# A change to a kernel

A Trainium2 kernel in raw Bass. Each change is traced through the code before it is run; then its result is given, and at the end why.

## The inputs

From the reference program:

~~~python
D_MODEL = 1024
BATCH = 1
SEQ = 256
DEPTH = 1
CHUNK = 64
N_MEM = 256
EPS = 1e-6
NEG_INF = -1e30
N_NORMS = 6
BRANCH_DIM = D_MODEL // 2
N_BRANCH = 3
HEAD_DIM = 64
A_Q_HEADS = BRANCH_DIM // HEAD_DIM
A_KV_HEADS = 2
A_GROUP = A_Q_HEADS // A_KV_HEADS
A_Q_DIM = A_Q_HEADS * HEAD_DIM
A_KV_DIM = A_KV_HEADS * HEAD_DIM
WINDOW = 128
WINDOW_CHUNKS = WINDOW // CHUNK
ATT_BLOCK = 128
SGU_CHUNK = 128
SGU_GROUPS = 4
SGU_DIM = BRANCH_DIM
SGU_GROUP_DIM = SGU_DIM // SGU_GROUPS
POOL_WINDOWS = (2, 4, 8, 16)
POOL_GROUPS = 4
POOL_DIM = BRANCH_DIM
POOL_GROUP_DIM = POOL_DIM // POOL_GROUPS
IN_SIZES = (A_Q_DIM, A_KV_DIM, A_KV_DIM, SGU_DIM, SGU_DIM, POOL_DIM, N_BRANCH * D_MODEL)
IN_DIM = A_Q_DIM + 2 * A_KV_DIM + 2 * SGU_DIM + POOL_DIM + N_BRANCH * D_MODEL
MEM_HEADS = 4
MEM_HEAD_DIM = 128
MEM_DIM = MEM_HEADS * MEM_HEAD_DIM
D_FF = 4 * D_MODEL
DEPTH_2 = 2
N_A = DEPTH_2 // 2
N_B = DEPTH_2 - N_A
N_HEADS = D_MODEL // HEAD_DIM
N_META = 16
BLOCK = 128
CONV_WIDTH = 3
def setup_inputs(seed=0):
    out = dict(first_inputs(seed))
    for name, value in second_inputs(seed + 1).items():
        if name != "x":
            out[name + "_2"] = value
    return out
def setup_inputs(seed=0):
    import zlib
    import numpy as np
    out = dict(_drawn_inputs(seed))
    spreads = {}
    factors = {'attn_sinks': 8.0,
     'norm_mix_g_2': 5.196,
     'norm_ffn_g_2': 4.959,
     'ffn_conv_b_2': 8.0,
     'rw_w1_2': 8.0,
     'rw_w2_2': 8.0,
     'rw_a0_2': 4.356,
     'rw_a1_2': 4.645,
     'rw_a2_2': 4.725,
     'rw_lnx_g_2': 64.0,
     'rw_lnx_b_2': 64.0,
     'kv_norm_g_2': 26.658,
     'final_norm_g_2': 8.082}
    for name, (base, spread) in spreads.items():
        noise = np.random.default_rng([zlib.crc32(name.encode()), seed]).standard_normal(out[name].shape)
        drawn = base * np.exp(spread * noise) if base else spread * noise
        out[name] = __import__('jax').numpy.asarray(drawn.astype(out[name].dtype))
    for name, factor in factors.items():
        out[name] = (out[name] * factor).astype(out[name].dtype)
    return out
~~~

## The kernel

This version passes the check below. Parts that the changes do not touch are left out, as marked.

~~~python
from contextlib import ExitStack
from dataclasses import dataclass
import numpy as np
import concourse.bass as bass
from concourse import mybir
ALU = mybir.AluOpType
ACT = mybir.ActivationFunctionType
F32 = mybir.dt.float32
AX_X = mybir.AxisListType.X
P = 128
D = 1024
KT = D // P
S = 256
# ... lines 14 to 47 left out
CH = 64
LEVELS = (2, 4, 8, 16, 32)
NC = 5
def shape_constants():
    i = np.arange(P)
    r, c = i[:, None], i[None, :]
    h, t = np.arange(P)[:, None] % CH, np.arange(CH)[None, :]
    parts = {
# ... lines 56 to 63 left out
        "pairs": (h // 2 == t // 2) & (h > t),
        "pairs0": (h // 2 == t // 2) & (h > t) & (h < META),
        "ident64": h == t,
        "scan": np.tile(((np.arange(L) != 0) & (np.arange(L) % CH != META)).astype(np.float32), (P, 1)),
# ... lines 68 to 70 left out
    for m in LEVELS:
        parts[f"level{m}"] = (h // (2 * m) == t // (2 * m)) & (h % (2 * m) >= m) & (t % (2 * m) < m)
    parts["centre"] = (r == c) - (r // CH == c // CH) / CH
# ... lines 74 to 108 left out
    def wait(self, eng, name, it=None):
# ... lines 110 to 117 left out
    def wait(self, eng, name, n=1):
        eng.wait_ge(self.sem, self.at[name] + n)
@dataclass
class Seven:
# ... lines 122 to 140 left out
    def pairs(self):
# ... lines 142 to 161 left out
def program(nc, stream, x_t, mem_t, meta_t, cols_d, consts_d, sinks_d, ws_t, b_sp, w_pool,
            w1_d, a1_d, g1_d, w2_d, a2_d, g2_d, out_t):
    with ExitStack() as ctx:
# ... lines 165 to 175 left out
        ps = ctx.enter_context(nc.psum_tensor("ps", [P, 8, 512], F32))
        def const(name, rows=P):
            a, b = CONST_AT[name]
            return consts[0:rows, a:b]
# ... lines 180 to 184 left out
        def over(a, n):
            return a.unsqueeze(1).to_broadcast([P, n, a.shape[1]])
        ident = const("ident")
# ... lines 188 to 284 left out
        for name, y, sums in (("gate", Seven(FIRST["in"] + 18, P, [4], (0, 2), TIGHT, 0, GATES, 0, True), 1),
# ... lines 286 to 298 left out
            n_pairs, n_groups = n_pairs + len(y.pairs()), n_groups + len(y.groups) * len(y.pairs())
            n_sums += sums
        def product_at(y, i, p, more=1):
            bank, at = y.place[p]
            return ps[:, y.banks[y.turn(i)] + bank, at * y.t:(at + more) * y.t]
# ... lines 304 to 342 left out
        gram = [two.take(KT, 2, 2 * CH) for _ in range(NC)]
        low = [two.take(KT, 2, CH) for _ in range(2)]
        uv = [two.take(KT, 2, CH) for _ in range(2)]
        akv = [two.take(KT, CH) for _ in range(2)]
        rhs_ = two.take(KT, CH)
        states = [two.take(KT, CH) for _ in range(2)]
        tmt = [two.take(KT, CH) for _ in range(NC)]
        two.at = lw_at
        tm = [two.take(KT, CH) for _ in range(2)]
        ysb = [two.take(KT, CH) for _ in range(2)]
# ... lines 353 to 391 left out
            XSUM[name], WSUM[name], QUADS[name] = square_x[name == "sb_q"], square_w, square_q
        SRC["gate"] = SRC["upq"] = h.rearrange("p (k b) t -> p k b t", b=2)
        XSUM["upq"] = [arena[:, y1_at + 512 * n:y1_at + 512 * (n + 1)].rearrange("p (k t) -> p k t", k=4)
                      for n in range(4)]
        WSUM["upq"] = [arena[:, a:a + 2048].rearrange("p (n k m) -> p n k m", n=4, k=4)
                      for a in (keys_at + 2048 + S, free_at + 2048)]
        XSUM["gate"] = [merged.rearrange("p n t -> p (n t)")[:, 512 * n:512 * (n + 1)].rearrange(
            "p (k t) -> p k t", k=4) for n in range(4)]
        WSUM["gate"] = [arena[:, a:a + 2048].rearrange("p (n k m) -> p n k m", n=4, k=4)
                        for a in (gates_at + 24 * S + 24 * P, keys_at)]
        QUADS["gate"] = [arena[:, a:a + 1024].rearrange("p (n t) -> p n t", n=8) for a in (lora_at, lora_at + 1024)]
        QUADS["upq"] = [arena[:, a:a + 1024].rearrange("p (n t) -> p n t", n=8) for a in (tmp_at, tmp_at + 1024)]
        assert keys_at + 2048 + S + 2048 <= tmp_at and tmp_at + 2048 <= width and y1_at + 2048 <= keys_at
        def x_quarters(name):
            x, t = SRC[name], SEVEN[name].t
            return x[:, :, 0, 0:t], x[:, :, 0, t:2 * t], x[:, :, 1, 0:t], x[:, :, 1, t:2 * t]
        def x_summed_quarters(name):
            t = [x[:, :, 0:SEVEN[name].t] for x in XSUM[name]]
            return t if len(t) == 4 else (t[0], t[1], x_quarters(name)[1], t[2])
        four = Space(arena, width)
        Q0 = [K0, P, 2 * P]
        ZW = sum(L - q for q in Q0)
        zs, ll, ee = [[four.take(2, ZW) for _ in range(n)] for n in (2, 2, 3)]
        vk2 = four.take(2, 3, P)
        assert four.at <= KT * L * 2 + 4 * L + F2 * L
        ZC = [0, L2, L2 + L - P]
        KW = [P, P, META]
        for name in ("upq", "rw_r", "rw_k", "rw_v", "lora", "exp_kk", "exp_rk", "rw_o", "ffa_up", "ffa_down",
                     "sb_k", "sb_v", "sb_q", "sb_o", "ffb_up", "ffb_down"):
            ev[name] = sem("ev_" + name)
        ld_l = sem("ld_lora")
        mixed, mix_part, gated = sem("mixed"), sem("mixed_slices"), sem("gated")
        lora_mm, head_mm = sem("lora_mm"), sem("head_mm")
        pe2 = Marks(sem("time_mix_pe"), "wa heads_turned g1 kk_sum")
        act2m = Marks(sem("time_mix_act"), "tw heads_kept tg tg1 kk_squared tg1_moved kk_root")
        dve2 = Marks(sem("time_mix_dve"), "wa_summed rk kk_floor kk_inv kkn")
        pool2 = Marks(sem("time_mix_pool"), "heads_scaled wa_scaled")
        y1_sq, hn_raw = sem("y1_squared"), sem("hn_raw")
        y_pe = Steps(sem("y_pe"), "centred_a:4 sum_a:1 spread_a0:1 centred_b:1 spread_a1:1 sum_b:1 spread_a2:1 spread_a3:1 spread_b:1")
        y_act = Steps(sem("y_act"), "squared_a:4 root_a:1 squared_b:1 root_b:1")
        y_dve = Steps(sem("y_dve"), "gated_a:4 var_a:1 inv_a:1 gated_b:1 var_b:1 inv_b:1")
        TA, TB = META + CH * (NC - 2), CH
        PART_A, PART_B = slice(0, TA), slice(TA, L)
        BANK_A, SPREAD_A = (2, 3, 0, 1), (2, 3, 7, 6)
        rkv, y_sq, same_head = en, k2, w2s[:, 0:P]
        head_at = lora_at + KT * (64 + 64 + 160) + 4 * D + 5 * KT * L + KT * NC
        assert head_at + 6 * P <= width
        def head_rows(n, rows=16):
            return slice(32 * (n % 4), 32 * (n % 4) + rows)
        def to_heads(n):
            a = CONST_AT["to_head"][0] + n * 16
            return consts[:, a:a + 32]
        def scaled_heads(n):
            return (arena[:, head_at + n * P:head_at + (n + 1) * P] if n < 6 else rs[:, (n - 6) * P:(n - 5) * P])[0:16, :]
        heads_by_gain = arena[:, tmp_at + KT * P:tmp_at + KT * P + KT * 16].rearrange("p (n h) -> p n h", n=KT)
        HALF = [slice(0, CH), slice(CH, P)]
        def span_of(c):
            t0 = 0 if c == 0 else META + CH * (c - 1)
            return t0, META if c == 0 else CH
        def levels_of(c):
            return LEVELS[:3] if c == 0 else LEVELS
        gram_ready, gram_masked = sem("gram_ready"), sem("gram_masked")
        slope_ready = sem("slope_ready")
        y_ready, y_masked = [sem(f"inv_y{i}") for i in range(2)], [sem(f"inv_y_masked{i}") for i in range(2)]
# ... lines 456 to 461 stand in the diff
        uu_ready, u_lower, u_upper = sem("u_ready"), sem("u_lower"), sem("u_upper")
        p_ready, state_done = sem("state_gain"), sem("state_done")
        o_ready, o_copied = sem("chunk_out"), sem("chunk_out_copied")
        scan_fed = sem("scan_fed")
        decays_summed, decays_up = sem("decays_summed"), sem("decays_up")
        ffc, ffs, ffm = sem("conv_tap"), sem("conv_silu"), sem("conv_product")
        res_sq, res_scaled, sq_added = sem("res_squared"), sem("res_scaled"), sem("squares_added")
        conv_done = sem("conv_summed")
        hq_scaled, final = sem("queries_scaled"), sem("final_slices")
        k_z, k_vt, k_vk, k_abs, k_exp, k_ln, k_zr, k_l1, k_l, k_sfx, k_arg, k_w, k_o, k_od = [
            sem("stick_" + x) for x in ("z vt vk abs exp ln zr l1 l sfx arg w o od").split()]
        def gps(n, w=L):
            return ps[:, n, 0:w]
        def second_sync(sp):
            for i in range(4):
                sp.wait_ge(final, i + 1)
                sp.dma_start(out_t[:, 2 * i:2 * i + 2, :], hf[:, 2 * i:2 * i + 2, META:L]).then_inc(stored, 16)
            sp.wait_ge(stored, 16 * 4)
        def second_tensor(pe, mm, tiles, total):
            def squares_at(i):
                if i < 3:
                    pe.wait_ge(sq_part, i + 1)
                else:
                    pe.wait_ge(sqd, 5)
                for k in (2 * i, 2 * i + 1):
                    last = mm(gps(6), const("mean"), xm[0][:, k, :], k == 0, k == KT - 1)
                return last
            def lora_now_and_back(i):
                for k in (2 * i, 2 * i + 1):
                    mm(gps(4), wa_now[:, k, :], res[:, k, :], k == 0, k == KT - 1)
                    last = mm(gps(5), wa_back[:, k, :], res[:, k, :], k == 0, k == KT - 1)
                return last
            pe.wait_ge(ld_l, 16 * 7)
            pool2.wait(pe, "wa_scaled")
            squares_at(0)
            lora_now_and_back(0)
            for i in range(1, 4):
                last = squares_at(i)
            last.then_inc(summed, 1)
            for i in range(1, 4):
                last = lora_now_and_back(i)
            pe2.reach(last, "wa")
            pe.wait_ge(rooted, 9)
            for n in range(KT):
                last = nc.tensor.transpose(ps[0:16, 6 + n // 4, (n % 4) * P:(n % 4 + 1) * P], heads_by_gain[:, n, :], ident)
            pe2.reach(last, "heads_turned")
            for i in range(4):
                pe.wait_ge(mix_part, i + 1)
                for n in range(4):
                    b = FIRST["rw_r"] + n
                    if i == 0:
                        arrived(pe, b)
                    for k in (2 * i, 2 * i + 1):
                        last = mm(gps(n), ring[:, b % RING, k * P:(k + 1) * P], xm[0][:, k, :], k == 0, k == KT - 1)
                    if i == 3:
                        last.then_inc(used, 1)
            def lora_in(m0, m1, bank):
                for k in range(KT):
                    last = mm(ps[0:m1 - m0, bank, 0:L], g1s[:, k, m0:m1], xm[2][:, k, :], k == 0, k == KT - 1)
                return last
            pe.wait_ge(mixed, 1)
            act2m.wait(pe, "heads_kept")
            lora_in(0, P, 6)
            pe2.reach(lora_in(P, 160, 7), "g1")
# ... lines 526 to 531 left out
            def lora_out(j, bank, freed, w, src, w_b=None, src_b=None):
                n = j % 8
                pe.wait_ge(*freed)
                last = mm(gps(bank), w[:, n * P:(n + 1) * P], src, True, w_b is None)
                if w_b is not None:
                    last = mm(gps(bank), w_b[0:32, n * P:(n + 1) * P], src_b, False, True)
# ... lines 538 to 567 left out
            def spread_kk(n, slot, freed):
                pe.wait_ge(*freed)
                mm(gps(beside(slot)), const("from_head")[head_rows(n), n * P:(n + 1) * P], s16a[head_rows(n), :]
# ... lines 571 to 614 left out
            def total_of(i, bank):
                pe.wait_ge(sq_added, i + 1)
                at = slice(K0 if i >= 2 else 0, L)
                mm(gps(bank, L - at.start), const("mean"), sqb[:, 0, at], True, False)
                pe.wait_ge(res_sq, 8 * i + 8)
                mm(gps(bank, L - at.start), const("mean"), sqb[:, 7, at], False, True).then_inc(summed, 1)
# ... lines 621 to 671 left out
        def seven_products(pe, mm, name, second=None, only=None, within=None):
# ... lines 673 to 677 left out
            for i in y.pairs() if only is None else (only,):
# ... lines 679 to 682 left out
                for g, n in enumerate(y.groups):
# ... lines 684 to 694 left out
                    for p in ORDER:
                        if p in (6, 7, 3):
                            pe.wait_ge(w_summed, done + {6: 2, 7: 3, 3: 4}[p])
                        bank = y.place[p][0]
                        for l in range(n):
                            last = mm(product_at(y, i, p), w_of[p][:, l, :], x_of[p][:, 4 * g + l, :],
                                      g == 0 and l == 0 and p == lead[bank],
                                      g == len(y.groups) - 1 and l == n - 1 and p == end[bank])
                        if g == len(y.groups) - 1 and p in (6, 4, 2):
                            last.then_inc(products, 1)
                    last.then_inc(used, 2)
        def keep_first_product(act, name, i):
            y = SEVEN[name]
            act.wait_ge(products, 3 * y.pair(i) + (3 if y.place[2][0] == y.place[1][0] else 1))
            if y.taken(i) > 0:
                act.wait_ge(ev[name], y.taken(i))
            nc.scalar.copy(QUADS[name][y.turn(i)][:, 0, 0:y.t], product_at(y, i, 1)).then_inc(p1_kept, 1)
        def weight_sums(dve, tt, name, i, g):
            y = SEVEN[name]
            b, done = y.block(i, g), 4 * y.group(i, g)
            a11, a12, a21, a22 = w_quarters(b)
            s1, s2, s3, s4 = [WSUM[name][y.group(i, g) % 2][:, x] for x in range(4)]
            arrived(dve, b)
            arrived(dve, b + 1)
            if y.step == 1 and (b - 4 >= y.block(y.i0) or not y.own):
                dve.wait_ge(used, b - 2)
            elif i >= y.i0 + 2 * y.step:
                dve.wait_ge(used, y.block(i - 2 * y.step + 1))
            tt(s1, a21, a22, ALU.add).then_inc(w_summed, 1)
            dve.wait_ge(w_summed, done + 1)
            tt(s2, s1, a11, ALU.subtract).then_inc(w_summed, 1)
            tt(s3, a11, a21, ALU.subtract).then_inc(w_summed, 1)
            dve.wait_ge(w_summed, done + 2)
            tt(s4, a12, s2, ALU.subtract).then_inc(w_summed, 1)
        def x_sums(link, tt, name, at=slice(None)):
            b11, b12, b21, b22 = [x[:, at, :] for x in x_quarters(name)]
            t1, t2, t3, t4 = [x[:, at, :] for x in x_summed_quarters(name)]
            link(tt(t1, b12, b11, ALU.subtract))
            link(tt(t2, b22, t1, ALU.subtract))
            tt(t3, b22, b12, ALU.subtract)
            tt(t4, b21, t2, ALU.subtract).then_inc(x_summed, 1)
        def seven_vector(dve, tt, name, quads, then=None, ready=1):
            y = SEVEN[name]
            work = [(name, i, g) for i in range(y.i0, y.n) for g in range(len(y.groups))]
            if then:
                work.append((then, SEVEN[then].i0, 0))
            for at, (_, i, g) in enumerate(work):
                if ready <= at + 1 < len(work):
                    weight_sums(dve, tt, *work[at + 1])
                if g == 0 and at and at < len(work) - bool(then):
                    quads(i - 1)
            quads(y.n - 1)
        def chunk_tensor(pe, mm):
            pairs = [(q, p) for q in range(KT) for p in range(2)]
            def toks(c):
                t0 = span_of(c)[0]
                return slice(t0, t0 + CH)
            def grams(c):
                for hq in range(2):
                    if c == 0 and hq == 0:
                        pe.wait_ge(scan_fed, 1)
                    if c:
                        pe.wait_ge(gram_masked, 4 * (c - 1) + 2 * hq + 2)
                    for q in range(4 * hq, 4 * hq + 4):
                        for s in range(2):
                            for p in range(2):
                                last = mm(ps[HALF[p ^ s], 4 + 2 * hq + p, (q % 4) * P:(q % 4 + 1) * P],
# ... lines 762 to 770 stand in the diff
                last.then_inc(slope_ready, 1)
            def flip(c):
                pe.wait_ge(y_masked[c % 2], past(c, 1) + 1)
                for q, p in pairs:
                    r = HALF[p]
                    last = mm(ps[HALF[1 - p], 2 * (c % 2), q * CH:(q + 1) * CH], ysb[c % 2][r, q, :],
                              const("ident64")[r, :])
# ... lines 778 to 794 stand in the diff
                            r = HALF[1 - p]
                            mm(ps[HALF[p], 2 * (c % 2) + 1, q * CH:(q + 1) * CH], tmt[c][r, q, :], ysb[c % 2][r, q, :])
                    for p in range(2):
                        r = HALF[1 - p]
                        last = mm(ps[r, 2 * (c % 2), q * CH:(q + 1) * CH], ysb[c % 2][r, q, :], tmt[c][r, q, :])
                last.then_inc(u_ready[c % 2], 1)
            def turn(c):
                if c == 0:
                    pe.wait_ge(gram_masked, 4 * NC)
                else:
                    pe.wait_ge(akv_copied, c)
                    pe.wait_ge(low_copied, 2 * c)
                if c < NC - 1:
                    for q in range(KT):
                        for s in range(2):
                            for p in range(2):
                                last = mm(ps[HALF[p ^ s], 6 + p, q * CH:(q + 1) * CH], bk[HALF[p], s, q, toks(c)],
                                          const("ident64")[HALF[p], :])
                    last.then_inc(turned, 1)
                if c >= 1:
                    pe.wait_ge(o_copied, c)
                for q, p in pairs:
                    last = mm(ps[HALF[1 - p], 5, q * CH:(q + 1) * CH], vv[HALF[p], q, toks(c)],
                              const("ident64")[HALF[p], :])
                last.then_inc(turned, 1)
            def keys(c):
                pe.wait_ge(v_copied, 2 * c + 2)
                if c < NC - 1:
                    pe.wait_ge(low_copied, 2 * c + 2)
                for q, p in pairs:
                    s_ = HALF[1 - p]
                    last = mm(ps[s_, 6, q * CH:(q + 1) * CH], gram[c][s_, q, p, 0:CH], uv[c % 2][s_, q, p, :])
                last.then_inc(akv_ready, 1)
            def recall(c):
                pe.wait_ge(state_done, c)
                for q, p in pairs:
                    r = HALF[p]
                    last = mm(ps[HALF[1 - p], 4, q * CH:(q + 1) * CH], ar[r, 0, q, toks(c)],
# ... lines 833 to 839 stand in the diff
                    pe.wait_ge(rhs_done, c)
                for q, p in pairs:
                    r = HALF[1 - p]
                    last = mm(ps[HALF[p], 4, q * CH:(q + 1) * CH], tmt[c][r, q, :],
                              (rhs_ if c else akv[0])[r, q, :])
                last.then_inc(uu_ready, 1)
            def gain(c):
                pe.wait_ge(u_lower, c + 1)
                pe.wait_ge(u_upper, c + 1)
                for q, p in pairs:
                    last = mm(ps[HALF[p], 4, q * CH:(q + 1) * CH], low[c % 2][:, q, p, :], uv[c % 2][:, q, p, :])
                last.then_inc(p_ready, 1)
            def answer(c):
                t0, w = span_of(c)
                if c == NC - 1:
                    pe.wait_ge(u_lower, c + 1)
                    pe.wait_ge(u_upper, c + 1)
                if c:
                    pe.wait_ge(v_copied, 2 * c + 2)
                for q in range(KT):
                    for p in range(2):
                        last = mm(ps[HALF[p], 5, q * CH:q * CH + w], uv[c % 2][:, q, p, :],
                                  gram[c][:, q, p, CH:CH + w], True, c == 0)
                    if c:
                        for p in range(2):
                            r = HALF[p]
                            last = mm(ps[r, 5, q * CH:q * CH + w], states[(c - 1) % 2][r, q, :],
                                      ar[r, 1, q, t0:t0 + w], False, True)
                last.then_inc(o_ready, 1)
            def centre_a(i):
                if i == 0:
                    pe.wait_ge(o_copied, NC - 1)
                mm(ps[:, BANK_A[i], 0:2 * TA], const("centre"), r_y[:, 2 * i:2 * i + 2, PART_A]).then_inc(y_pe.sem, 1)
            def spread_a(i):
                for n in (2 * i, 2 * i + 1):
                    last = mm(ps[:, SPREAD_A[i], (n % 2) * TA:(n % 2 + 1) * TA], scaled_heads(n), s16a[0:16, PART_A])
                last.then_inc(y_pe.sem, 1)
            grams(0)
            slope(0)
            slope(1)
            grams(1)
            flip(0)
            flip(1)
            for m in LEVELS[:3]:
                grow_y(0, m)
                grow_y(1, m)
                grams(LEVELS.index(m) + 2)
                grow_u(0, m)
                grow_u(1, m)
            slope(2)
            grow_y(1, 16)
            turn(0)
            flip(2)
            grow_u(1, 16)
            grow_y(2, 2)
            grow_y(1, 32)
            keys(0)
            grow_u(2, 2)
            grow_u(1, 32)
            slope(3)
            grow_y(2, 4)
            solve(0)
            flip(3)
            grow_u(2, 4)
            grow_y(2, 8)
            grow_y(3, 2)
            gain(0)
            answer(0)
            grow_u(2, 8)
            grow_u(3, 2)
            turn(1)
            grow_y(2, 16)
            grow_y(3, 4)
            keys(1)
            recall(1)
            grow_u(2, 16)
            grow_u(3, 4)
            grow_y(2, 32)
            grow_y(3, 8)
            solve(1)
            grow_u(2, 32)
            grow_u(3, 8)
            slope(4)
            gain(1)
            answer(1)
            grow_y(3, 16)
            turn(2)
            flip(4)
            grow_u(3, 16)
            grow_y(4, 2)
            grow_y(3, 32)
            keys(2)
            recall(2)
            grow_u(4, 2)
            grow_u(3, 32)
            grow_y(4, 4)
            solve(2)
            grow_u(4, 4)
            grow_y(4, 8)
            gain(2)
            answer(2)
            grow_u(4, 8)
            turn(3)
            grow_y(4, 16)
            keys(3)
            recall(3)
            grow_u(4, 16)
            solve(3)
            grow_y(4, 32)
            gain(3)
            answer(3)
            grow_u(4, 32)
# ... lines 952 to 958 stand in the diff
            recall(4)
            y_act.wait(pe, "squared_a", 4)
            for n in range(KT):
                last = mm(ps[0:16, 7, 0:TA], const("to_head")[:, n * 16:(n + 1) * 16], y_sq[:, n, PART_A],
                          n == 0, n == KT - 1)
            last.then_inc(y_pe.sem, 1)
            solve(4)
            answer(4)
            y_dve.wait(pe, "inv_a")
            spread_a(0)
            pe.wait_ge(o_copied, NC)
            mm(ps[:, 0, :], const("centre"), r_y[:, :, PART_B]).then_inc(y_pe.sem, 1)
            spread_a(1)
            y_act.wait(pe, "squared_b")
            for n in range(KT):
                last = mm(ps[0:16, 4, 0:TB], const("to_head")[:, n * 16:(n + 1) * 16], y_sq[:, n, PART_B],
                          n == 0, n == KT - 1)
            last.then_inc(y_pe.sem, 1)
            spread_a(2)
            spread_a(3)
        def keep_busy(pe, mm, n):
            for _ in range(n):
                mm(ps[:, 6, L:512], const("ones"), consts[:, 0:512 - L])
        def z_products(pe, mm, u):
            b = u % 2
            if u >= 2:
                pe.wait_ge(k_zr, u - 1)
            for i in range(3):
                for p in range(2):
                    r = slice(64 * p, 64 * p + 64)
                    last = mm(ps[0:KW[i], 2 * b + p, ZC[i]:ZC[i] + L - Q0[i]], kT[r, u, i * P:i * P + KW[i]],
                              compact(qT)[r, u, Q0[i] - K0:L2])
            last.then_inc(k_z, 1)
            if u == 1:
                keep_busy(pe, mm, 10)
            if u >= 1:
                pe.wait_ge(k_vk, u)
            for n in range(3):
                last = nc.tensor.transpose(ps[0:KW[n], 7, n * P:(n + 1) * P], vT[:, u, n * P:n * P + KW[n]], ident)
            last.then_inc(k_vt, 1)
        def stick_tensor(pe, mm, t):
            u, b = t - 1, (t - 1) % 2
            if t == 0:
                z_products(pe, mm, 0)
            if 0 <= u < KT:
                pe.wait_ge(k_l, u + 1)
                if u >= 1:
                    pe.wait_ge(k_arg, u)
                for e in range(2):
                    for i in range(3):
                        last = mm(ps[:, 4 + e, ZC[i]:ZC[i] + L - Q0[i]], const("after")[0:KW[i], :],
                                  ll[b][0:KW[i], e, ZC[i]:ZC[i] + L - Q0[i]], True, i == 2)
                        for j in range(i + 1, 3):
                            w, at = L - Q0[j], ZC[i] + Q0[j] - Q0[i]
                            last = mm(ps[:, 4 + e, at:at + w],
                                      const("ones")[0:KW[j], :], ll[b][0:KW[j], e, ZC[j]:ZC[j] + w], False, j == 2)
                last.then_inc(k_sfx, 1)
            if t + 1 < KT:
                z_products(pe, mm, t + 1)
            if 0 <= u < KT:
                pe.wait_ge(k_vk, u + 1)
                if u == 0:
                    keep_busy(pe, mm, 6)
                if u >= 1:
                    pe.wait_ge(k_od, u)
# ... lines 1024 to 1036 left out
        def second_scalar(act, link, f, root):
# ... lines 1038 to 1055 left out
            def lora_kept(j, bank):
                act.wait_ge(lora_mm, j + 1)
                if j < 16:
                    n = j // 2
                    ins = f((bb if j % 2 else lw)[:, n, :], gps(bank), ACT.Sigmoid, bias=col("a0" if j % 2 else "w0", n))
                else:
                    ins = cp(gg[:, j - 16, :], gps(bank))
# ... lines 1063 to 1131 left out
        def chunk_scalar(act):
            f, cp = nc.scalar.activation, nc.scalar.copy
            def turn(c):
                if c < NC - 1:
# ... lines 1136 to 1138 left out
                    for p in range(2):
# ... lines 1140 to 1142 left out
                        else:
                            ins = f(low[0][:, :, p, :], src, ACT.Copy, scale=const("meta_rows")[:, 0:1])
# ... lines 1145 to 1148 left out
                for p in range(2):
                    s_ = HALF[1 - p]
# ... lines 1151 to 1158 left out
            def upper(c):
                act.wait_ge(uu_ready, c + 1)
                cp(uv[c % 2][HALF[1], :, 1, :], ps[HALF[1], 4, :].rearrange("p (q j) -> p q j", q=KT)
# ... lines 1162 to 1205 left out
        def second_vector(dve, link, v, tt, stt, ts, inverse_root, take):
# ... lines 1207 to 1210 left out
            for i in range(4):
                c = slice(2 * i, 2 * i + 2)
                dve.wait_ge(hn_raw, i + 1)
                link(tt(hn[:, c, :], hn[:, c, :], over(rs[:, 0:L], 2), ALU.mult))
# ... lines 1215 to 1241 left out
            for q in range(KT):
                ins = v.tensor_tensor_scan(cum[:, q, :], const("scan"), lw[:, q, :], 0.0, ALU.mult, ALU.add)
# ... lines 1244 to 1250 left out
            link(tt(same_head, ident, const("centre"), ALU.subtract))
# ... lines 1252 to 1275 left out
            v.tensor_copy(dec, ep[:, :, META - 1:L:CH])
# ... lines 1277 to 1287 left out
            def variance(name, bank, part, t):
                y_pe.wait(dve, "sum_" + name)
                ts(s16a[0:16, part], ps[0:16, bank, 0:t], 1.0 / 64, GN_EPS, ALU.mult, ALU.add).then_inc(y_dve.sem, 1)
# ... lines 1291 to 1358 left out
            def quads_scaled(name, i, dst):
# ... lines 1360 to 1368 left out
                link(tt(uv, two(7), over(u2, 2), ALU.add))
# ... lines 1370 to 1372 left out
                tt(dst, dst, over(rs[:, at], 2), ALU.mult).then_inc(ev[name], 2)
# ... lines 1374 to 1396 left out
            for t in range(KT + 2):
                stick_vector(dve, t, tt, stt, ts, cpv)
            dve.wait_ge(k_od, KT)
            x_sums(link, tt, "sb_o")
            weight_sums(dve, tt, "sb_o", 1, 0)
            add_to_res("sb_o", 2)
            seven_vector(dve, tt, "sb_o", lambda i: quads_to_res("sb_o", i, 2))
            weight_sums(dve, tt, "ffb_up", 1, 0)
            dve.wait_ge(res_scaled, 8 * 3)
            x_sums(link, tt, "ffb_up")
            inverse_root(12, L2)
            ffn_vector(dve, link, tt, stt, "ffb", 1, quads_scaled)
            seven_vector(dve, tt, "ffb_down", lambda i: quads_to_res("ffb_down", i, 3), ready=2)
            inverse_root(13, L2)
            dve.wait_ge(res_scaled, 8 * 4)
            for i in range(4):
                part = hf[:, 2 * i:2 * i + 2, META:L]
                tt(part, part, over(rs[:, META - K0:L2], 2), ALU.mult).then_inc(final, 1)
        def ffn_vector(dve, link, tt, stt, name, layer, quads_scaled):
            b = FIRST[name + "_up"]
            width = L - tokens(name).start
            uu, cu, act2 = uu_of[name], cu_of[name], act2_of[name]
            wc = COLS["conv_w"] + layer * 3 * 2 * F2
            dve.sem_inc(ffm, 2)
            up, down = name + "_up", name + "_down"
            for m in range(F2):
                if m % 2:
                    quads_scaled(up, m, uu[:, (2 * m) % 4:(2 * m) % 4 + 2, :])
                    if m + 2 < F2:
                        weight_sums(dve, tt, up, m + 2, 0)
                else:
                    for s in (2 * m, 2 * m + 1):
                        dve.wait_ge(used, b + s + 1)
                        tt(uu[:, s % 4, :], gps(3 + 4 * (s % 2), width), rs[:, 0:width], ALU.mult).then_inc(ev[up], 1)
                if m >= F2 - 2:
                    weight_sums(dve, tt, down, 0, m - F2 + 2)
                for s in (2 * m, 2 * m + 1):
                    dve.wait_ge(ffc, layer * 2 * F2 + s + 1)
                    for back, tap in ((1, 1), (2, 0)):
                        at = wc + tap * 2 * F2 + s
                        c = cu[:, s % 4, back:width]
                        ins = stt(out=c, in0=uu[:, s % 4, 0:width - back], scalar=cols[:, at:at + 1], in1=c, op0=ALU.mult,
                                  op1=ALU.add)
                        if back == 1:
                            link(ins)
                        else:
                            ins.then_inc(conv_done, 1)
                dve.wait_ge(conv_done, layer * 2 * F2 + 2 * m + 2)
                dve.wait_ge(ffs, layer * F2 + m + 1)
                tt(act2[:, m, :], cu[:, (2 * m) % 4, :], cu[:, (2 * m + 1) % 4, :], ALU.mult).then_inc(ffm, 1)
                if m % 4 == 3 or m == F2 - 1:
                    dve.wait_ge(ffm, layer * (2 + F2) + 2 + m + 1)
                    x_sums(link, tt, down, slice(m // 4 * 2, (m + 1) // 2))
        def chunk_vector(dve, link, v, tt, cpv, gate_a, variance, inverse):
            def blocks(bank):
                return ps[:, bank, :].rearrange("p (q j) -> p q j", q=KT)
            ident = over(const("ident64"), KT)
            def grams(c):
                for hq in range(2):
                    dve.wait_ge(gram_ready, 2 * c + hq + 1)
                    for p in range(2):
                        tt(gram[c][:, 4 * hq:4 * hq + 4, p, :],
                           ps[:, 4 + 2 * hq + p, :].rearrange("p (q j) -> p q j", q=4),
                           over(const("causal" if c else "causal0"), 4), ALU.mult).then_inc(gram_masked, 1)
            def slope(c):
# ... lines 1462 to 1468 stand in the diff
            def flip(c):
                dve.wait_ge(u_ready[c % 2], past(c, 1) + 1)
                tt(tmt[c], blocks(2 * (c % 2)), ident, ALU.add).then_inc(t_added[c % 2], 1)
            def grow_y(c, m):
# ... lines 1473 to 1484 stand in the diff
                dve.wait_ge(akv_copied, c + 1)
                tt(rhs_, akv[c % 2], blocks(4), ALU.add).then_inc(rhs_done, 1)
            def lower(c):
                dve.wait_ge(uu_ready, c + 1)
                cpv(uv[c % 2][HALF[0], :, 0, :], ps[HALF[0], 4, :].rearrange("p (q j) -> p q j", q=KT)
                    ).then_inc(u_lower, 1)
            def gain(c):
                dve.wait_ge(p_ready, c + 1)
                d = dec[:, :, c:c + 1].to_broadcast([P, KT, CH])
                if c:
                    link(tt(states[c % 2], states[(c - 1) % 2], blocks(4), ALU.add))
                    tt(states[c % 2], states[c % 2], d, ALU.mult).then_inc(state_done, 1)
                else:
                    tt(states[0], blocks(4), d, ALU.mult).then_inc(state_done, 1)
            grams(0)
            slope(0)
            slope(1)
            grams(1)
            flip(0)
            flip(1)
            for m in LEVELS[:3]:
                grow_y(0, m)
                grow_y(1, m)
                grams(LEVELS.index(m) + 2)
                grow_u(0, m)
                grow_u(1, m)
            slope(2)
            grow_y(1, 16)
            flip(2)
            grow_u(1, 16)
            grow_y(2, 2)
            grow_y(1, 32)
            grow_u(2, 2)
            grow_u(1, 32)
            slope(3)
            grow_y(2, 4)
            lower(0)
            flip(3)
            grow_u(2, 4)
            grow_y(2, 8)
            grow_y(3, 2)
            gain(0)
            grow_u(2, 8)
            grow_u(3, 2)
            grow_y(2, 16)
            grow_y(3, 4)
            recall(1)
            grow_u(2, 16)
            grow_u(3, 4)
            grow_y(2, 32)
            grow_y(3, 8)
            lower(1)
            grow_u(2, 32)
            grow_u(3, 8)
            slope(4)
            gain(1)
            grow_y(3, 16)
            flip(4)
            grow_u(3, 16)
            grow_y(4, 2)
            grow_y(3, 32)
            recall(2)
            grow_u(4, 2)
            grow_u(3, 32)
# ... lines 1549 to 1569 left out
        def stick_vector(dve, t, tt, stt, ts, cpv):
            b, c, e = t % 2, (t - 1) % 2, ee[t % 3]
            if t < KT:
# ... lines 1573 to 1576 left out
                for i in range(3):
                    q0 = Q0[i] - i * P
                    at = slice(ZC[i], ZC[i] + KW[i] - q0)
                    stt(out=zs[b][:, :, at], in0=z[:, :, at], scalar=0.125, in1=over(const("strict_neg")[:, q0:KW[i]], 2),
# ... lines 1581 to 1635 left out
        def _(pe):
            def mm(out, lhs, rhs, start=True, stop=True):
                return nc.tensor.matmul(out, lhs, rhs, start=start, stop=stop)
# ... lines 1639 to 1667 left out
            def total(bank, src, n, t, which, matrix="mean", squares=None):
                for k in range(n):
                    if squares:
                        slice_done(sq_part, sqd, squares, k)
                    last = mm(ps[:, bank, 0:t], const(matrix), src[:, k, :], k == 0, k == n - 1)
# ... lines 1673 to 1686 left out
            mm(ps[:, 2, 0:S], const("mean"), y1[:, 0, :]).then_inc(summed, 1)
# ... lines 1688 to 1780 left out
            mm(ps[:, 0, 0:S], const("mean"), sq[:, 0, :], True, False)
            tail_act.wait(pe, "out", 15)
            mm(ps[:, 0, 0:S], const("mean"), sq[:, 7, :], False, True).then_inc(summed, 1)
# ... lines 1784 to 1786 left out
            for j in range(4):
# ... lines 1788 to 1794 left out
                if j == 1:
                    pe.wait_ge(ev["mem_k"], GB + 1)
                    tail_dve.wait(pe, "hm_added")
                    mm(ps[:, 4, 0:S], const("mean"), sq[:, 0, :], True, False)
                    mm(ps[:, 4, 0:S], const("mean"), sq[:, 1, :], False, True).then_inc(summed, 1)
# ... lines 1800 to 1849 left out
            def total_ym(hh):
                tail_dve.wait(pe, ("ym_added0", "ym_added1")[hh])
                for k in range(4):
                    last = mm(ps[:, 6 + hh, 0:P], const("mean"), sq[:, k, HALVES[hh]], k == 0, k == 3)
# ... lines 1854 to 1879 left out
            def total_hf():
                pe.wait_ge(rooted, 7)
                tail_dve.wait(pe, "hf_added")
                mm(ps[:, 7, 0:S], const("mean"), sq[:, 0, :], True, False)
                mm(ps[:, 7, 0:S], const("mean"), sq[:, 1, :], False, True).then_inc(tail_pe.sem, 1)
# ... lines 1885 to 1891 left out
            def total_yf(tiles_of):
                for k in tiles_of:
# ... lines 1894 to 1897 left out
                    last = mm(ps[:, 6, 0:S], const("mean"), sq[:, k, :], k == 0, k == KT - 1)
# ... lines 1899 to 1903 left out
            for _ in range(8):
                mm(ps[:, 7, L:512], const("ones"), consts[:, 0:512 - L])
            second_tensor(pe, mm, tiles, total)
        @block.scalar
        def _(act):
            link = Chain(act, act_chain)
            f = nc.scalar.activation
            def root(bank, t, scale=1.0, which=0):
                act.wait_ge(summed, which)
                f(rs[:, 0:t], ps[:, bank, 0:t], ACT.Sqrt, bias=eps_c, scale=scale).then_inc(rooted, 1)
# ... lines 1914 to 2071 left out
        def _(dve):
# ... lines 2073 to 2078 left out
            def residual_yf():
                inverse_root(8, S)
                for i in range(4):
                    c = slice(2 * i, 2 * i + 2)
                    dve.wait_ge(yg_done, 1 + i // 3)
                    link(tt(y1[:, c, :], y1[:, c, :], over(rs[:, 0:S], 2), ALU.mult))
# ... lines 2085 to 2095 left out
            for i in range(4):
                c = slice(2 * i, 2 * i + 2)
                tt(h[:, c, :], hu[:, c, :], over(rs[:, 0:S], 2), ALU.mult).then_inc(norm_part if i < 3 else normed, 1)
# ... lines 2099 to 2105 left out
            def gate_quads(i):
# ... lines 2107 to 2116 left out
                link(tt(uv, two(7), over(u2, 2), ALU.add))
# ... lines 2118 to 2128 left out
            tt(memn, memn, over(rs[:, 0:S], KT), ALU.mult).then_inc(normed0, 1)
# ... lines 2130 to 2132 left out
            for r in range(2):
# ... lines 2134 to 2138 left out
                for q in range(8 // per):
                    ins = stt(out=sc[:, per * q:per * q + per, :],
                              in0=ps[:, 4 + q, :].rearrange("p (a b) -> p a b", a=per), scalar=0.125,
                              in1=over(const(mask), per), op0=ALU.mult, op1=ALU.add)
# ... lines 2143 to 2168 left out
            tt(sv, sv, over(rs[:, 0:S], 4), ALU.mult).then_inc(arms_dve.sem, 1)
# ... lines 2170 to 2218 left out
            for i in range(4):
                c = slice(2 * i, 2 * i + 2)
                link(tt(y1[:, c, :], y1[:, c, :], over(rs[:, 0:S], 2), ALU.mult))
# ... lines 2222 to 2261 left out
            def residual_ym(hh):
# ... lines 2263 to 2266 left out
                for g in range(2):
                    x, y = xr[:, 4 * g:4 * g + 4, HALVES[hh]], y1[:, 4 * g:4 * g + 4, HALVES[hh]]
                    link(tt(y, y, over(r, 4), ALU.mult))
# ... lines 2270 to 2288 left out
            def quads_squared(i):
# ... lines 2290 to 2297 left out
                link(tt(uv, two(7), over(u2, 2), ALU.add))
# ... lines 2299 to 2334 left out
        def _(pool):
# ... lines 2336 to 2351 left out
            inv = const("inv_cnt").rearrange("p (a b) -> p a b", a=4)
# ... lines 2353 to 2363 left out
            pool2.reach(g.tensor_tensor(heads_by_gain, const("to_head").rearrange("p (n h) -> p n h", n=KT),
# ... lines 2365 to 2409 left out
    both = lambda w: w.reshape(*w.shape[:-1], 2, F2, P).swapaxes(-3, -2).reshape(w.shape)
# ... lines 2411 to 2448 left out
~~~

## The check

Each version is built for the chip and then run in the instruction-level simulator with its race detector on. The run must end, and the outputs must be finite and agree with the reference within bounds. A version can fail by a data race, a semaphore race, a deadlock, NaN or inf, wrong values, a read of memory that it has not written, or a refusal by the build. The simulator fills memory that was never written with NaN and refuses most reads of bytes that still belong to an earlier tile.

## Change 1, to the kernel above

~~~diff
--- before.py
+++ after.py
@@ -456,6 +456,10 @@
         u_ready, t_added = [sem(f"inv_u{i}") for i in range(2)], [sem(f"inv_added{i}") for i in range(2)]
         def past(c, more):
             return sum(len(levels_of(d)) + more for d in range(c % 2, c, 2))
+        def added_in(c):
+            return 2 * len(levels_of(c)) + 1
+        def added_before(c):
+            return sum(added_in(d) for d in range(c % 2, c, 2))
         turned, low_copied, v_copied = sem("chunk_turned"), sem("low_copied"), sem("v_copied")
         akv_ready, akv_copied = sem("akv_ready"), sem("akv_copied")
         as_ready, rhs_done = sem("state_read"), sem("rhs_done")
@@ -762,9 +766,9 @@
                                           bk[HALF[p], s, q, toks(c)], ar[HALF[p], :, q, toks(c)])
                     last.then_inc(gram_ready, 1)
             def slope(c):
-                bank = 2 * (c % 2)
+                bank = 2 * (c % 2) + 1
                 if c >= 2:
-                    pe.wait_ge(t_added[c % 2], past(c, 2))
+                    pe.wait_ge(t_added[c % 2], added_before(c))
                 for q, p in pairs:
                     r = HALF[p]
                     last = mm(ps[r, bank, q * CH:(q + 1) * CH], ar[r, 0, q, toks(c)], bk[r, 0, q, toks(c)])
@@ -778,17 +782,18 @@
                 last.then_inc(u_ready[c % 2], 1)
             def grow_y(c, m):
                 li = LEVELS.index(m)
-                pe.wait_ge(t_added[c % 2], past(c, 2) + li + 2)
+                pe.wait_ge(t_added[c % 2], added_before(c) + 2 * li + 1)
                 if li == 0:
                     pe.wait_ge(gram_masked, 4 * c + 4)
                 for q, p in pairs:
                     r = HALF[p]
-                    last = mm(ps[HALF[1 - p], 2 * (c % 2), q * CH:(q + 1) * CH], gram[c][r, q, p, 0:CH],
+                    last = mm(ps[HALF[1 - p], 2 * (c % 2) + 1, q * CH:(q + 1) * CH], gram[c][r, q, p, 0:CH],
                               tm[c % 2][r, q, :])
                 last.then_inc(y_ready[c % 2], 1)
             def grow_u(c, m):
                 li = LEVELS.index(m)
                 pe.wait_ge(y_masked[c % 2], past(c, 1) + li + 2)
+                pe.wait_ge(t_added[c % 2], added_before(c) + 2 * li + 2)
                 for q in range(KT):
                     if m != levels_of(c)[-1]:
                         for p in range(2):
@@ -833,7 +838,7 @@
                               states[(c - 1) % 2][r, q, :])
                 last.then_inc(as_ready, 1)
             def solve(c):
-                pe.wait_ge(t_added[c % 2], past(c, 2) + 2 + len(levels_of(c)))
+                pe.wait_ge(t_added[c % 2], added_before(c) + added_in(c))
                 if c == 0:
                     pe.wait_ge(akv_copied, 1)
                 else:
@@ -952,7 +957,7 @@
             centre_a(0)
             centre_a(1)
             turn(4)
-            pe.wait_ge(t_added[0], past(4, 2) + 2 + len(levels_of(4)))
+            pe.wait_ge(t_added[0], added_before(4) + added_in(4))
             centre_a(2)
             centre_a(3)
             keys(4)
@@ -1462,7 +1467,7 @@
                 dve.wait_ge(slope_ready, c + 1)
                 if c >= 2:
                     dve.wait_ge(u_ready[c % 2], past(c, 1))
-                tt(ysb[c % 2], blocks(2 * (c % 2)), over(const("pairs" if c else "pairs0"), KT),
+                tt(ysb[c % 2], blocks(2 * (c % 2) + 1), over(const("pairs" if c else "pairs0"), KT),
                    ALU.mult).then_inc(y_masked[c % 2], 1)
                 dve.wait_ge(y_masked[c % 2], past(c, 1) + 1)
                 tt(tm[c % 2], ysb[c % 2], ident, ALU.add).then_inc(t_added[c % 2], 1)
@@ -1473,12 +1478,12 @@
                 li = LEVELS.index(m)
                 dve.wait_ge(y_ready[c % 2], past(c, 0) + li + 1)
                 dve.wait_ge(u_ready[c % 2], past(c, 1) + li + 1)
-                tt(ysb[c % 2], blocks(2 * (c % 2)), over(const(f"level{m}"), KT), ALU.mult).then_inc(y_masked[c % 2], 1)
+                tt(ysb[c % 2], blocks(2 * (c % 2) + 1), over(const(f"level{m}"), KT), ALU.mult).then_inc(y_masked[c % 2], 1)
             def grow_u(c, m):
                 li = LEVELS.index(m)
                 dve.wait_ge(u_ready[c % 2], past(c, 1) + li + 2)
                 if m != levels_of(c)[-1]:
-                    tt(tm[c % 2], tm[c % 2], blocks(2 * (c % 2) + 1), ALU.add)
+                    tt(tm[c % 2], tm[c % 2], blocks(2 * (c % 2) + 1), ALU.add).then_inc(t_added[c % 2], 1)
                 tt(tmt[c], tmt[c], blocks(2 * (c % 2)), ALU.add).then_inc(t_added[c % 2], 1)
             def recall(c):
                 dve.wait_ge(as_ready, c)
~~~

### Trace

1. The hunks in order.
- H1 adds `added_in(c)` = 2·levels+1 and `added_before(c)`, its sum over earlier chunks of the same parity.
- H2: PE `slope` moves from bank 2(c%2) to 2(c%2)+1; its `t_added` wait uses `added_before`.
- H3: PE `grow_y` writes the odd bank and waits for +2li+1; PE `grow_u` gains a wait for +2li+2.
- H4: `solve` waits for the full count.
- H5: the wait before `centre_a(2)` uses the full count.
- H6: vector `slope` reads the odd bank.
- H7: vector `grow_y` reads the odd bank; the `tm` add in vector `grow_u` now increments `t_added`.

2. Count of `t_added`. Vector `slope` gives 1, `flip` 1, each non-final `grow_u` 2, the final one 1. With L levels that is 2+2(L-1)+1 = 2L+1. Chunk 0 has L=3, so 7; the others have L=5, so 11. `added_before` is 0, 0, 7, 11, 18 for c=0..4. Semaphore 0 ends at 7+11+11 = 29, semaphore 1 at 22. H1 matches the increments.

3. Can `t_added` be met by a different increment? Every printed increment is on VectorE. The Trainium skill says the VectorE queue is strict FIFO and that an engine-attached increment fires on completion. The sequence per chunk is: 1 = slope `tm`, 2 = flip `tmt`, 3 = `tm` after m=2, 4 = `tmt` after m=2, and so on. Each threshold names one instruction.

4. `slope(c)`. For c=0 and 1 there is no `t_added` wait; banks 1 and 3 are written. For c=2 the wait is 7, the final `tmt` add of chunk 0. The last reader of bank 1 in chunk 0 is the `grow_y(0,8)` mask, earlier than that. For c=3 the wait is 11 and for c=4 it is 18, met the same way. Vector `slope` reads the same odd bank after `slope_ready` c+1.

5. Vector `slope` overwrites `ysb` and `tm`. `u_ready` gets L+1 per chunk, so `past(2,1)` = 4 covers PE `grow_u(0,8)`, the last reader of `ysb[0]`. The last PE reader of `tm[0]` is `grow_y(0,8)`, whose `y_ready` VectorE already waited for. The read of `ysb` in the `tm` add still follows a `y_masked` wait.

6. `flip(c)`, now alone in the even bank at chunk start. Is bank 0 free at `flip(2)`? Its last reader is the final `tmt` add of chunk 0, which is count 7 and was waited for by `slope(2)` earlier on the same PE queue. `flip` also waits for `y_masked` before reading `ysb`. While PE writes bank 0, VectorE may still be adding identity from `ysb` to make `tm`; that add touches no PSUM.

7. PE `grow_y(c,m)`. At li=0 the wait is +1, weaker than before: flip's `tmt` add may still be running. It reads the even bank and writes `tmt`; `grow_y` reads `gram` and `tm` and writes the odd bank. No overlap and no shared bank. The slope mask read the odd bank before the `tm` add, so count 1 covers it. At li=1 the wait is +3, the new `tm` increment: both the operand and the odd-bank reader are done. At li=4 it is +9, the `tm` add after m=16 (slope, flip, then counts 3, 5, 7, 9 are `tm`). Right.

8. PE `grow_u(c,m)` reads `tmt` and `ysb` and writes the odd and even banks. The `y_masked` wait past+li+2 covers the vector `grow_y` read of the odd bank, which is essential now that both share it. The new wait +2li+2 is 2 at li=0 (flip), 4 at li=1, 10 at li=4: always the newest `tmt` add, the last reader of the even bank. For chunk 0, li=2 waits for 6, present since m=2 and 4 gave 3..6.

9. Same-engine read after write on VectorE. The `tmt` add of `grow_u` reads the previous `tmt`; the path is `t_added` +2li+2, PE `grow_u`, `u_ready` +li+2. The `tm` add reads the previous `tm`; the path is +2li+1, PE `grow_y`, then masks and PE `grow_u`. The `ysb` overwrite in `grow_y` follows the slope read of `ysb` through count 1 and `y_ready`. A weaker wait thus leaves no pair open; the Trainium skill's warning that DRAIN does not order these is met by semaphores.

10. Row tiles. Different row tiles of one tiling mode writing one bank and quadrant at once collide, by the Trainium skill. In the odd bank `slope` writes half p from rows p and `grow_y` half 1-p from rows p: separated by count 1. `grow_u` there writes half p from rows 1-p, the same tile pairing as `grow_y`. In the even bank `flip` is crossed and `grow_u` straight: separated by +2li+2. Straight-to-crossed at the next chunk is separated by the `added_before` wait. All close.

11. Deadlock. The new `grow_u` wait names a vector instruction that precedes the vector `grow_y` mask already waited for, so it adds no cycle. `slope(2)` wants 7, produced by `grow_u(0,8)`, earlier in both lists. `slope(3)` wants 11 after `grow_u(1,32)` in both; `slope(4)` wants 18 after `grow_u(2,32)` in both. `solve(0)` wants 7, long present; `solve(1)` wants 11, satisfied before `slope(3)`.

12. The tail. `solve(4)` and the wait before `centre_a(2)` want 18+11 = 29, the final `tmt` add, so banks 0 and 1 are free. `centre_a(0)` and `centre_a(1)` use banks 2 and 3 after `o_copied` 4, which follows `answer(3)` and so `solve(3)` at 22. Closed. The vector lines for chunk 4's tail are partly left out.

13. First use of banks 1 and 3. They were first written by `grow_u(0,2)` and `grow_u(1,2)` behind vector masks; now `slope(0)` and `slope(1)` write them behind `grams(0)`, which waits for `scan_fed`. Could an earlier reader of these banks remain? The preceding PE lines and the ones raising `scan_fed` are left out. The inputs `bk` and `ar` are the end products of that stage. Nothing printed shows a late reader, though none is excluded.

14. Values: writer and reader moved together in both `slope` and `grow_y`, `flip` stays even on both sides, and `grow_u` is unchanged. The algebra is the same.

15. Weighing. The counts and bank handovers before chunk 4's tail close on printed lines, the first write of banks 1 and 3 apart. The riskiest new access is `grow_y` and `grow_u` sharing the odd bank, closed by `y_masked` past+li+2 one way and +2li+1 the other. The main remaining exposure is the earlier first write of banks 1 and 3, which would be a data race. The forecast is a pass.

Verdict before the run: it passes the check (chance of passing: 84 in 100).

### Result

The version passed the check. It also gave the right result on a Trainium2 chip.

## Why change 1 passed

A near version failed with a data race:

~~~text
PsumBankConflict: PSUM bank conflict (core 0): PE WRITE(ps) and the earlier DVE READ(ps) both use PSUM bank 0, partitions 64-95, and nothing orders them: the earlier instruction is DVE instruction #674 and engine PE is only synchronized with DVE instructions through #668.
Prior Instruction I-11057 : DVE TensorTensor wait:S[inv_u0]>=1 out=[dt.float32@arena_set+32672:[[38376, 128], [1, 512]]] in=[dt.float32@ps_set:[[4096, 128], [1, 512]], dt.float32@consts_set+1152:[[3544, 128], [0, 8], [1, 64]]] op=AluOpType.add  update:S[inv_added0]++1
[cut]
~~~

From that version to this one:

~~~diff
--- before.py
+++ after.py
@@ -767,5 +767,5 @@
                     last.then_inc(gram_ready, 1)
             def slope(c):
-                bank = 2 * (c % 2)
+                bank = 2 * (c % 2) + 1
                 if c >= 2:
                     pe.wait_ge(t_added[c % 2], added_before(c))
@@ -788,5 +788,5 @@
                 for q, p in pairs:
                     r = HALF[p]
-                    last = mm(ps[HALF[1 - p], 2 * (c % 2), q * CH:(q + 1) * CH], gram[c][r, q, p, 0:CH],
+                    last = mm(ps[HALF[1 - p], 2 * (c % 2) + 1, q * CH:(q + 1) * CH], gram[c][r, q, p, 0:CH],
                               tm[c % 2][r, q, :])
                 last.then_inc(y_ready[c % 2], 1)
@@ -1468,5 +1468,5 @@
                 if c >= 2:
                     dve.wait_ge(u_ready[c % 2], past(c, 1))
-                tt(ysb[c % 2], blocks(2 * (c % 2)), over(const("pairs" if c else "pairs0"), KT),
+                tt(ysb[c % 2], blocks(2 * (c % 2) + 1), over(const("pairs" if c else "pairs0"), KT),
                    ALU.mult).then_inc(y_masked[c % 2], 1)
                 dve.wait_ge(y_masked[c % 2], past(c, 1) + 1)
@@ -1479,5 +1479,5 @@
                 dve.wait_ge(y_ready[c % 2], past(c, 0) + li + 1)
                 dve.wait_ge(u_ready[c % 2], past(c, 1) + li + 1)
-                tt(ysb[c % 2], blocks(2 * (c % 2)), over(const(f"level{m}"), KT), ALU.mult).then_inc(y_masked[c % 2], 1)
+                tt(ysb[c % 2], blocks(2 * (c % 2) + 1), over(const(f"level{m}"), KT), ALU.mult).then_inc(y_masked[c % 2], 1)
             def grow_u(c, m):
                 li = LEVELS.index(m)
~~~

The riskiest change is the weaker wait in PE `grow_y`: `added_before(c) + 2 * li + 1`. At c=0, li=0 it is 1, which only the `tm` add of vector `slope(0)` supplies. The `tmt` add of `flip(0)`, count 2, may still be reading bank 0. The passing version is safe because `grow_y` writes `2 * (c % 2) + 1`, bank 1, whose last vector reader is the slope mask, before count 1. Bank 0 is next written by PE `grow_u`, behind `+ 2 * li + 2`, here 2.

The near version kept that weak wait but wrote `2 * (c % 2)`. Its message names a DVE add of bank 0 with `wait:S[inv_u0]>=1` and `update:S[inv_added0]++1`, which is `flip(0)`. The PE writer is unnamed, likely `grow_y(0,2)`, whose p=0 product goes to `HALF[1]`, partitions 64-95 included. DVE #668 fits the mask of `slope(1)`, which PE `flip(1)` waits for.

The deciding rule is in the PSUM page and the message: two engines on one bank and quadrant need an order. Before the change, `grow_y` also wrote bank 0, but waited for `past(c, 2) + li + 2`, which is 2 at that point and so covers `flip(0)`. The passing version ran right on the chip; the near version on a chip is not run.

The trace in hindsight. The forecast was right. Step 7 decided it: at li=0 the wait of 1 leaves the `tmt` add of flip running, and only the odd bank makes that harmless. Step 8 adds the wait of 2 that guards the even bank. Recounted: 7 and 11 increments per chunk, `added_before` 0, 0, 7, 11, 18, ends of 29 and 22, `past(2,1)` = 4. Step 13 rested on left-out lines before the first write of banks 1 and 3, and step 12 on the left-out vector tail; the pass settles both doubts for the simulator, and the chip run gave right results.

To carry over. When a PE wait is lowered to an earlier vector increment, list the vector instructions between the old and new counts and check that none still reads the PSUM bank and quadrant the PE writes next. When two results then share the other bank, check the waits for both handovers there.
